# A change to a kernel

A Trainium2 kernel in raw Bass. Each change is traced through the code before it is run; then its result is given, and at the end why.

## The inputs

From the reference program:

~~~python
D_MODEL = 1024
BATCH = 1
SEQ = 512
DEPTH = 2
GRID_W = 64
CTX_LEN = 256
N_MIXERS = 2
NORM_EPS = 1e-6
DN_QK_HEADS = 8
DN_V_HEADS = 16
DN_HEAD_K = 128
DN_HEAD_V = 128
DN_KEY_DIM = DN_QK_HEADS * DN_HEAD_K
DN_VAL_DIM = DN_V_HEADS * DN_HEAD_V
DN_CONV_DIM = 2 * DN_KEY_DIM + DN_VAL_DIM
DN_CONV_K = 5
DN_CHUNK = 64
DN_IN_DIM = DN_CONV_DIM + DN_VAL_DIM + 4 * DN_V_HEADS
DT_MIN = 0.001
DT_MAX = 0.1
ATT_Q_HEADS = 8
ATT_KV_HEADS = 2
ATT_HEAD_DIM = 128
ATT_Q_DIM = ATT_Q_HEADS * ATT_HEAD_DIM
ATT_KV_DIM = ATT_KV_HEADS * ATT_HEAD_DIM
ATT_IN_DIM = ATT_Q_DIM + 2 * ATT_KV_DIM + ATT_Q_DIM
ATT_BLOCK = 128
ROPE_THETA = 10000.0
N_DN_LAYERS = (DEPTH + N_MIXERS - 1) // N_MIXERS
N_ATT_LAYERS = DEPTH // N_MIXERS
F32 = jnp.float32
DEPTH_2 = 1
N_MEM = 256
MAX_POS_OFFSET = 1024
BLOCK = 128
RMS_EPS = 1e-6
NEG_INF = -1e30
MLA_HEADS = 8
MLA_NOPE = 64
MLA_ROPE = 32
MLA_V = 64
MLA_QK_DIM = MLA_NOPE + MLA_ROPE
MLA_Q_RANK = 384
MLA_KV_RANK = 256
DIL_GROUPS = 3
def setup_inputs(seed=0):
    out = dict(first_inputs(seed))
    for name, value in second_inputs(seed + 1).items():
        if name != "x":
            out[name + "_2"] = value
    return out
def setup_inputs(seed=0):
    import zlib
    import numpy as np
    out = dict(_drawn_inputs(seed))
    spreads = {}
    factors = {'norm_g': 6.398,
     'dn_o_norm_g': 8.0,
     'att_q_norm_g': 8.0,
     'att_k_norm_g': 8.0,
     'mla_q_norm_2': 3.714,
     'g_mem_2': 3.301,
     'conv_b_2': 6.98}
    for name, (base, spread) in spreads.items():
        noise = np.random.default_rng([zlib.crc32(name.encode()), seed]).standard_normal(out[name].shape)
        drawn = base * np.exp(spread * noise) if base else spread * noise
        out[name] = __import__('jax').numpy.asarray(drawn.astype(out[name].dtype))
    for name, factor in factors.items():
        out[name] = (out[name] * factor).astype(out[name].dtype)
    return out
~~~

## The kernel

This version passes the check below. Parts that the changes do not touch are left out, as marked.

~~~python
import itertools
import math
from contextlib import ExitStack
import numpy as np
import concourse.bass as bass
from concourse import mybir
F32 = mybir.dt.float32
I32 = mybir.dt.int32
ALU = mybir.AluOpType
ACT = mybir.ActivationFunctionType
AX = mybir.AxisListType.X
MUL, ADD, SUB, MAX = ALU.mult, ALU.add, ALU.subtract, ALU.max
LN_SET = "natural_log_exp_and_others"
T_ALL, T_CTX, T_LAT = 768, 256, 512
# ... lines 15 to 28 left out
class Signals:
# ... lines 30 to 45 left out
    def mark(self, name, *which):
        return self.count((name, *which), self.engine + "_" + STAGE.get(name.split("_")[0], name.split("_")[0]), 1)
    def landed(self, name, *which):
        return self.count((name, *which), name, 16)
    def at(self, name, *which):
        if self.dry:
            return None, 0
        sem, value = self.events[(name, *which)]
        return self.sems[sem], value
class Issued:
    def then_inc(self, sem, by):
        return self
# ... lines 58 to 65 left out
    def wait_ge(self, sem, value):
        pass
class Line:
    def __init__(self, e):
        self.e, self.met = e, {}
    def wait_ge(self, sem, value):
        if self.met.get(id(sem), 0) < value:
            self.met[id(sem)] = value
            self.e.wait_ge(sem, value)
# ... lines 75 to 97 left out
def bc(ap, axis, shape):
    return ap.unsqueeze(axis).to_broadcast(shape)
# ... lines 100 to 176 left out
SEVEN = ("P1", "P2", "P6", "P5", "P7", "P3", "P4")
def dn_order():
    def project(j):
        return [("proj", j, n, part) for n in range(4) for part in range(4)]
    def conv(j, n, first=0, last=5):
        return [("conv", j, n, q) for q in range(first, last)]
    def unit(j, p, name):
        return [("pair", j, p, name, part) for part in range(2)]
# ... lines 185 to 193 stand in the diff
    yield from p[6:8]
    yield "ab", 0
    yield from conv(0, 1)
    yield from p[8:10]
    yield "ab", 1
    yield "silu", 0, 0, 1
    yield "norm_sq", 0, 0
    yield p[10]
    yield "ab", 2
    yield "norm", 0, 0
    yield p[11]
# ... lines 205 to 210 stand in the diff
    yield "kn", 0
# ... lines 212 to 222 stand in the diff
        def z_add(name):
# ... lines 224 to 237 stand in the diff
            if j:
                yield "zg", j - 1
            yield "silu", j, 2, 3
            yield from unit(k, 0, "P3")
            yield "solve", j, 1
            yield "pair_add", k, 0, "P3"
            yield from unit(k, 0, "P4")
# ... lines 245 to 248 left out
            yield from unit(k, 1, "P1") + unit(k, 1, "P2") + unit(k, 1, "P6")
            for i in range(9, 16):
                yield "solve", j, i
            yield from unit(k, 1, "P5")
            yield "solved", j
            yield "pair_add", k, 1, "P2"
            if j:
# ... lines 256 to 271 stand in the diff
                      [("norm_x", k, 0), ("norm", k, 1)] + zh[10:12],
                      z_add("P3") + zh[12:] + [("norm_x", k, 1)], []]
            if j == 0:
                behind = [[x for x in more if x not in z and x != ("pair_add", 0, 2, "P2")] for more in behind]
            if k == 7:
                behind[7] = [("silu", 7, 2, 3)]
        else:
            p = [("mod_k", n, x) for n in (4, 5) for x in range(8)][1:] + zh
            out = [("out", 0, k, (0, 1)) for k in DN_OUT[:14]]
            behind = [*(out[a:a + 2] for a in range(0, 14, 2)), []]
            behind[2] += [("zg", 7)]
# ... lines 283 to 288 stand in the diff
                yield "solve", 7, i
                yield from p[3 + i:4 + i] if i < 6 else p[2 * i - 3:2 * i - 1] if i < 13 else []
# ... lines 291 to 295 left out
                if i == 14:
                    yield "pair_add", 7, 2, "P2"
            yield "solved", 7
            yield "fin_y", 6
            yield "pair_add", 7, 2, "P5"
            yield from p[23:25]
            yield "pair_add", 7, 2, "P7"
            yield from p[25:27]
            yield "pair_add", 7, 2, "P3"
            yield from p[27:]
        for (what, size), more in zip(JOINS, behind):
            for g in range(3):
                yield what, size, j, g
# ... lines 309 to 320 stand in the diff
                within[s] = [out.pop(0)]
            for s in (1, 3):
                after[s] = [out.pop(0)]
        for s in range(6):
            yield "scan_s", j, s, 0
            yield "scan_s", j, s, 1
            yield from scale[s][:1]
            yield "scan_v", j, s, 0
            yield "scan_v", j, s, 1
            yield from scale[s][1:2]
            yield from within[s]
# ... lines 332 to 334 left out
            yield from scale[s][2:]
# ... lines 336 to 338 left out
            if (j, s) == (6, 0):
# ... lines 340 to 355 stand in the diff
        yield "osq", j
# ... lines 357 to 367 left out
    at, live, free, pending = 0, [], list(range(lanes)), []
# ... lines 369 to 385 left out
        while pending and not any(row is x for x in live for row in pending[0][1]):
# ... lines 387 to 395 left out
def gqa_order():
# ... lines 397 to 399 left out
    for i, s in enumerate(own):
# ... lines 401 to 403 left out
        if s[0] == "weights":
            row += 1
            now = min(len(beside), len(beside) * (i + 1) // till)
            if done < 16 <= now:
                yield from beside[done:16]
                yield "att_silu", 0
                silu, done, now = row, 16, max(now, 19)
            yield from beside[done:now]
            if now == len(beside) > done:
                yield "att_silu", 1
                silu = row
# ... lines 415 to 420 left out
def program(nc, D):
    ctx = ExitStack()
    with ctx:
        S = Signals(lambda name: ctx.enter_context(nc.semaphore(name)))
        at, mark, landed = S.at, S.mark, S.landed
        WORDS = 57232
        arena = ctx.enter_context(nc.sbuf_tensor("arena", [128, WORDS], F32))
        ps = ctx.enter_context(nc.psum_tensor("ps", [128, 8, 512], F32))
# ... lines 429 to 436 left out
        def K(name, a=0, b=None):
            lo, hi = CONST[name]
            return cst[:, lo + a:hi if b is None else lo + b]
# ... lines 440 to 442 left out
        ident, ones, eps = K("ident"), K("ones"), K("eps")
# ... lines 444 to 460 left out
        gt, beta, eg, neg_eg, bkdec, gl = (take(192) for _ in range(6))
# ... lines 462 to 464 left out
        o_ms, nbeta = take(12), take(192)
        at_Yf = top[0]
        Yf, PT, AT, Sst = take(6 * 512), take(6 * 512), take(6 * 512), take(512)
        at_XL = top[0]
        rr, vn, vd, qs = (take(512) for _ in range(4))
# ... lines 470 to 473 left out
        sqA, rsA = take(T_ALL), take(T_ALL)
# ... lines 475 to 648 left out
        def cols(x, c, d, h0, n=2):
            a = c * 32 + d * 16 + h0
            return x[:, a:a + n]
# ... lines 652 to 666 left out
            return x.rearrange("p (l m f) -> p m f l", m=4, f=4)
        def grouped(x, g):
# ... lines 669 to 675 stand in the diff
        def place(c, d, h):
            return c * 512 + h * 256 + d * 128
# ... lines 678 to 697 left out
                return [x[:, m * T_PAD:(m + 1) * T_PAD] for m in range(2)]
            return [raw_of(j, 2 * p + m)[:, 2:772] for m in range(2)]
# ... lines 700 to 706 stand in the diff
            return (0, 1, 7) if (j, p) == (7, 2) else PAIR_BANKS[p]
        PAIRS = [(1, 0)]
# ... lines 709 to 712 left out
        def partners(size, d):
            a = (size // 32) * 64 + d * 32
            return bc(K("join", a, a + 32).rearrange("p (b t) -> p b t", t=size), 1, [128, 4, 32 // size, size])
# ... lines 716 to 726 left out
        ROWS = slice(0, 96)
        SCAN = list(zip([0, 1, 2, 3, 4, 5], [1, 0, 5, 4, 3, 2]))
# ... lines 729 to 810 left out
        def sync_program(e):
# ... lines 812 to 820 left out
            def fetch(i):
# ... lines 822 to 830 left out
                if name == "br" and n:
                    e.wait_ge(*at("branch_pe", n - 1, 3))
                    e.dma_start(ring[s][:, 0:2048], parts[0]).then_inc(*landed("br_half", n))
                    e.wait_ge(*at("branch_pe", n - 1, 7))
                    a, parts = 2048, parts[1:]
                for p, part in enumerate(parts):
                    last = p == len(parts) - 1
                    e.dma_start(ring[s][:, a:a + part.shape[1]], part).then_inc(
                        *landed(f"ring{s}", name, n, *([] if last else [p])))
                    a += part.shape[1]
                held[s] = name, n
            def blocks_in(j):
                e.wait_ge(*at("blocks_out", j, 1, 6 if j else 7))
                if j:
                    e.wait_ge(*at("blocks_side", j, 7))
# ... lines 846 to 851 stand in the diff
                        *landed("inverses_out", j, n))
# ... lines 853 to 855 left out
                e.wait_ge(*at("inv_act", j, "turned"))
# ... lines 857 to 868 left out
            for i in range(ahead + 1):
                if i == ahead:
                    e.wait_ge(*at("mu0_u", 7))
                    for q, size in enumerate((16, 32)):
                        for n in range(3):
                            e.dma_start(joined[size][n], D["join"][q]).then_inc(*landed(f"in_joins{size}", n))
                fetch(i)
            for what, *which in dn_order():
                if what == "turn" and which == [7, 1]:
                    e.wait_ge(*at("v", 7, 1))
                    e.dma_start(ada_g, D["ada_w"][4]).then_inc(*landed("in_ada0", 1))
# ... lines 880 to 884 left out
                    fetch(ahead)
# ... lines 886 to 891 stand in the diff
                    for q in range(8):
                        block_out(e, which[0], 0, 2, q).then_inc(*landed("blocks_out", which[0], 0, q))
                elif what == "blocks":
                    for c in range(2, 6):
                        e.wait_ge(*at("inv_dve", which[0], c, "AT"))
                    for q in range(0, 8, 2 if which[0] else 1):
# ... lines 898 to 904 stand in the diff
                    result_in(0, 3, [arena[:, mark_raw:mark_raw + 6 * T_ALL]])
                elif what == "mod_k" and which == [5, 7]:
# ... lines 907 to 910 left out
                elif what == "x" and which[:3] == [32, 7, 0]:
                    fetch(DELTA + 1)
                    e.wait_ge(*at("inv_pe", 7, 2, "y", 16))
                    result_in(5, 6, [arena[:, at_joined:at_joined + 2 * T_ALL]])
                    h, x = (y.rearrange("p (k n) -> p k n", k=8) for y in (hT, D["xT"]))
                    e.dma_start(h[:, :, 256:768], x[:, :, 258:770]).then_inc(*landed("in_h", 0))
                    e.dma_start(h[:, :, 0:256], x[:, :, 0:256]).then_inc(*landed("in_h", 1))
                elif what == "solved":
# ... lines 919 to 921 left out
                    for q in range(8):
                        back_turned(e, which[0], q).then_inc(*landed("back_turned", which[0], q))
                    for q in range(0, 8, 2):
                        back(e, which[0], q).then_inc(*landed("back", which[0], q))
            e.wait_ge(*at("scan_o_pe", 7, 5))
            for n in range(3):
                if n == 2:
                    e.wait_ge(*at("fin_pe", 7))
                e.dma_start(ada1[n], D["ada_w"][6 + n]).then_inc(*landed(f"in_ada{n}", 2))
# ... lines 931 to 945 left out
        def tensor_program(e):
            S.of("pe")
            emptied = {b: None for b in range(8)}
            def take_banks(*banks):
                for b in banks:
                    if emptied[b]:
                        e.wait_ge(*at(*emptied[b]))
            def leave_banks(event, *banks):
                for b in banks:
                    emptied[b] = event
# ... lines 956 to 964 left out
            def mod_k(n, k):
# ... lines 966 to 1038 left out
            def ab(step):
                if step == 0:
                    w = slab("ab", 0)
                    e.wait_ge(*here("ab", 0))
# ... lines 1043 to 1049 left out
                    m.then_inc(*mark("ab_pe", "in"))
                    leave_banks(("ab_lg",), 4)
                elif step == 2:
                    e.wait_ge(*at("ab_g"))
                    take_banks(4, 5)
                    for d in range(2):
                        e.matmul(ps[:, 5, d * 96:d * 96 + 96].rearrange("p (c h) -> p c h", c=6),
                                 K("tri", d * 128, d * 128 + 128), gv[:, d], start=True, stop=True)
# ... lines 1058 to 1064 stand in the diff
                if part == 0:
                    e.wait_ge(*here("dn", j))
# ... lines 1067 to 1109 left out
            def turn(j, h):
                e.wait_ge(*at("silu", j, 2 + h))
                b, x = 0 if j == 7 else 2, conv_of(j, 2 + h)
                take_banks(b, b + 1)
                for c in range(6):
                    a = c * 128 + (4 if c >= 2 else 2)
                    m = e.transpose(ps[:, b + c // 4, (c % 4) * 128:(c % 4) * 128 + 128], x[:, a:a + 128], ident)
                m.then_inc(*mark("turn_pe", j, h))
                leave_banks(("v", j, h), b, b + 1)
            def kn(j):
                e.wait_ge(*at("qk", j, 1))
                take_banks(0, 1)
                for c in range(6):
                    m = e.transpose(ps[:, c // 4, (c % 4) * 128:(c % 4) * 128 + 128],
# ... lines 1124 to 1142 stand in the diff
                e.matmul(ps[:, b, 0:128], kc, kc, start=True, stop=True)
                e.matmul(ps[:, b, 128:256], kc, qc, start=True, stop=True).then_inc(*mark("inv_pe", j, c, "KK"))
                leave_banks(("inv_dve", j, c, "QK"), b)
            def turner(U):
                return cst[U, CONST["ident"][0] + U.start:CONST["ident"][0] + U.stop]
            def join_x(j, g):
                b = JOIN_BANKS[g]
                e.wait_ge(*at("inv_act", j, g, "y", 16))
# ... lines 1151 to 1154 left out
                m.then_inc(*mark("inv_pe", j, g, "x", 32))
                leave_banks(("inv_dve", j, g, "x", 32), b)
            def join_p(size, j, g):
# ... lines 1158 to 1160 left out
                else:
                    e.wait_ge(*at("inv_dve", j, g, "x", 32))
# ... lines 1163 to 1291 left out
            for what, *which in dn_order():
# ... lines 1293 to 1296 left out
                elif what == "ab":
                    ab(*which)
                elif what == "mod_k":
                    mod_k(*which)
# ... lines 1301 to 1305 left out
                    turn(*which)
                elif what == "kn":
# ... lines 1308 to 1315 stand in the diff
                    halves_x(*which[1:]) if which[0] == 64 else join_x(*which[1:])
                elif what == "p":
# ... lines 1318 to 1383 left out
            def rows(tag, what, lane, h, q, P, width, b, scores):
# ... lines 1385 to 1398 left out
            for what, *which in gqa_order():
# ... lines 1400 to 1422 left out
                elif what in ("scores", "weights", "turn_p"):
                    lane, h, q = which
# ... lines 1425 to 1539 left out
            for what, *which in lane_order(8, dilated(0)):
# ... lines 1541 to 1555 left out
                else:
                    lane, h, q = which
# ... lines 1558 to 1594 left out
            for g in range(3):
# ... lines 1596 to 1600 left out
                for what, *which in lane_order(4, dilated(g + 1) if g < 2 else memory()):
# ... lines 1602 to 1621 left out
                    else:
                        lane, h, q = which
# ... lines 1624 to 1650 left out
            for what, *which in after_mix:
# ... lines 1652 to 1657 left out
                elif what == "pv":
                    h, = which
                    P = PT_mem[h % 2].rearrange("p (c q) -> p c q", c=2)
# ... lines 1661 to 1669 left out
                elif what in ("scores", "weights", "turn_p"):
                    lane, h, q = which
# ... lines 1672 to 1743 left out
        def scalar_program(e):
            S.of("act")
            def copy(out, x, scale=None):
                if scale is None:
                    return e.activation(out, x, ACT.Copy)
                return e.activation(out, x, ACT.Copy, scale=scale)
# ... lines 1750 to 1784 left out
            e.activation(rstd0, rstd0, ACT.Exp, scale=-0.5).then_inc(*mark("mu0_r", 1))
            for n in (0, 2, 3):
                e.wait_ge(*at("mod_pe", n))
                copy(row[0:2, n * 512:(n + 1) * 512], ps[0:2, n % 2, :]).then_inc(*mark("mod_row", n))
            e.wait_ge(*at("mu0_u", 7))
            e.dma_start(dtb, D["dt_bias"].partition_broadcast(128)).then_inc(*landed("in_dtb"))
            e.dma_start(expa, D["a_log"].partition_broadcast(128)).then_inc(*landed("in_alog"))
            lgv = lg.rearrange("p (c a x) -> p c a x", c=6, a=2)
            tv = tmp.rearrange("p (c x) -> p c x", c=6)
            def dch(x):
                return x.rearrange("p (c d h) -> p d c h", c=6, d=2)
            def ab(step):
                if step == 0:
                    e.wait_ge(*at("ab_pe", "in"))
                    copy(lg, ps[:, 4, 0:384]).then_inc(*mark("ab_lg"))
                    e.wait_ge(*at("ab_lg"))
                    e.activation(tv, lgv[:, :, 0, :], ACT.Exp, scale=-1.0).then_inc(*mark("ab_eb"))
                    e.wait_ge(*at("in_alog"))
                    e.activation(expa, expa, ACT.Exp).then_inc(*mark("ab_ea"))
                elif step == 1:
# ... lines 1805 to 1807 left out
                    e.activation(tm2, tm2, ACT.Exp, scale=-1.0).then_inc(*mark("ab_sp", 1))
                    e.wait_ge(*at("ab_sp", 1))
# ... lines 1810 to 1821 stand in the diff
                e.wait_ge(*at("pads"))
                b1, b2 = PROJ0[n]
                copy(r[:, 260:772], ps[:, b1, :])
                copy(r[:, 2:258], ps[:, b2, 0:256]).then_inc(*mark("raw", j, n))
            def pair_snap(j, p, name):
                if name not in ("P1", "P6", "P7", "P4"):
                    return
# ... lines 1829 to 1836 stand in the diff
                elif j == 7:
# ... lines 1838 to 1841 left out
                copy(pair_half(j, p, place_), ps[:, pair_banks(j, p, name)[0], 0:HALF_PAD]).then_inc(*mark(f"pair_{event}", j, p))
            def silu(j, *tiles):
                if j >= 2:
                    e.wait_ge(*at("scan_o_pe", j - 2, 5))
                for n in tiles or range(4):
# ... lines 1847 to 1851 left out
                    e.wait_ge(*at("conv", j, n))
                    e.activation(o1, c[:, 2:258], ACT.Silu)
                    e.activation(o2, c[:, 260:772], ACT.Silu).then_inc(*mark("silu", j, n))
                e.preload_act_table_set(LN_SET)
            def norm(j, n):
                e.wait_ge(*at("nrm_pe", j, n))
                if n:
                    e.wait_ge(*at("qk", j, 0))
                elif j:
                    e.wait_ge(*at("qk", j - 1, 1))
                b = 6 if j else 0
                e.activation(rsA, psf[:, b * 512:b * 512 + T_ALL], ACT.Ln, bias=eps).then_inc(*mark("nrm_ln", j, n))
# ... lines 1864 to 1866 left out
                else:
                    m = e.activation(rsA, rsA, ACT.Exp, scale=-0.5)
                m.then_inc(*mark("nrm_r", j, n))
            def kn(j):
                e.wait_ge(*at("kn_pe", j))
                copy(kN[j % 2], psf[:, 0:T_ALL]).then_inc(*mark("kn", j))
            def zg(j):
                for event in ("c11", "c12", "c21", "c22"):
                    e.wait_ge(*at(f"pair_{event}", j, 2))
                e.activation(zg_of(j), zg_of(j), ACT.Silu).then_inc(*mark("z_silu", j))
# ... lines 1877 to 1902 stand in the diff
            def blocks(j):
                e.wait_ge(*at("blocks_in1", j))
                copy(Ab[ROWS, 256:512].rearrange("p (a b) -> p a b", b=16), turned(Ab[ROWS, 512:768])).then_inc(
                    *mark("inv_act", j, "blocks"))
            def solved(j):
                e.wait_ge(*at("solved", j))
                copy(Ab[ROWS, 512:768].rearrange("p (a b) -> p a b", b=16), turned(XT[ROWS, 0:256]))
                copy(XT[ROWS, 512:768].rearrange("p (a b) -> p a b", b=16), turned(XT[ROWS, 256:512])).then_inc(
                    *mark("inv_act", j, "turned"))
            def join_y(size, j, g):
                e.wait_ge(*at("inv_pe", j, g, "y", size))
# ... lines 1914 to 1919 left out
                m.then_inc(*mark("inv_act", j, g, "y", size))
            def halves_y(j, g):
                e.wait_ge(*at("inv_pe", j, g, "y", 64))
# ... lines 1923 to 1926 left out
                m.then_inc(*mark("inv_act", j, g, "y", 64))
# ... lines 1928 to 1930 left out
            def scan_s(j, s, d):
# ... lines 1932 to 1936 left out
                for h in range(2):
                    m = copy(un(qs, 2 * d + h), ps[:, 5 + 2 * d, h * 128:h * 128 + 128],
                             scale=cols(eg, SCAN[s][d], d, 2 * j + h, 1))
                m.then_inc(*mark("scan_qs", j, s, d))
            def scan_v(j, s, d):
# ... lines 1942 to 1944 left out
                for h in range(2):
                    m = copy(un(vn, 2 * d + h), ps[:, 4 + 2 * d, h * 128:h * 128 + 128],
                             scale=cols(beta, SCAN[s][d], d, 2 * j + h, 1))
# ... lines 1948 to 2057 left out
            def rows(tag, what, lane, h, q, P, small, width, b, es, out, freed, biased=False, den=None, nm=None):
# ... lines 2059 to 2070 left out
            for what, *which in gqa_order():
# ... lines 2072 to 2082 left out
                elif what in ("scores", "weights", "turn_p"):
                    lane, h, q = which
# ... lines 2085 to 2087 left out
            for n in range(8):
                o = hT[:, n * T_ALL + 256:(n + 1) * T_ALL]
                e.wait_ge(*at("att_out_ev", n))
                for v in range(2):
                    if n >= 3:
                        e.wait_ge(*at("fin_add", n - 2, v))
                    e.activation(squares2[n % 2][v] if n else (sumA, sumB)[v], o, ACT.Square,
                                 scale=V("final_g", n, n + 1) if v else 1.0).then_inc(*mark("fin_sq", n, v))
# ... lines 2096 to 2138 left out
            def snaps(tag, i, p, name):
# ... lines 2140 to 2143 left out
                place_, event = {"P1": (11, "snap1"), "P6": (12, "snap2"), "P7": (22, "snap3"), "P4": (21, "c21")}[name]
# ... lines 2145 to 2154 left out
            for what, *which in lane_order(8, dilated(0)):
                if what.startswith("dil"):
                    project_dilated(what, *which)
                elif what != "pv":
                    lane, h, q = which
# ... lines 2160 to 2181 left out
            for g in range(3):
                for what, *which in lane_order(4, dilated(g + 1) if g < 2 else memory()):
# ... lines 2184 to 2187 left out
                    elif what != "pv":
                        lane, h, q = which
# ... lines 2190 to 2195 left out
            def gate(br, p, name):
                n, out = 2 * p, seven_out("gate", br, p)
                if name in ("P1", "P6", "P7") and (br or p):
                    before = (br, n - 2) if p else (br - 1, 6)
# ... lines 2200 to 2203 left out
                bias = [V("b_gate", br * 8 + x, br * 8 + x + 1) for x in (n, n + 1)]
# ... lines 2205 to 2217 left out
            for what, *which in after_mix:
# ... lines 2219 to 2230 left out
                elif what in ("scores", "weights", "turn_p"):
                    lane, h, q = which
# ... lines 2233 to 2245 left out
            def up_tap(n):
# ... lines 2247 to 2254 left out
                e.activation(zb[n % 4], up[n % 4][:, 0:512], ACT.Identity, bias=V("conv_b", t, t + 1),
                             scale=V("conv_w", 3 * t, 3 * t + 1)).then_inc(*mark("up_tap", n))
# ... lines 2257 to 2280 left out
        def vector_program(e):
# ... lines 2282 to 2335 left out
            def ab(step):
# ... lines 2337 to 2356 left out
                    e.tensor_scalar(neg_eg, eg, -1.0, None, MUL).then_inc(*mark("ab_neg"))
            def pair_add(j, p, name):
                _, b, c = pair_banks(j, p, name)
                place_, bank, old, new = {"P2": (11, c, "snap1", "c11"), "P5": (12, b, "snap2", "u4"),
# ... lines 2361 to 2365 left out
            def conv(j, n, q):
                cw, r, o = V("conv", 5 * (4 * j + n), 5 * (4 * j + n) + 5), raw_of(j, n), conv_of(j, n)[:, 2:772]
                if q == 0:
                    if j:
                        for event in ("c21", "c22") if n % 2 else ("c11", "c12"):
                            e.wait_ge(*at(f"pair_{event}", j, n // 2))
                        e.wait_ge(*at("v", j - 1, 1))
                    else:
                        e.wait_ge(*at("raw", j, n))
                    e.wait_ge(*at("pads"))
                    e.tensor_scalar(o, r[:, 0:770], cw[:, 0:1], None, MUL).then_inc(*mark("tap", j, n, 0))
                else:
                    e.wait_ge(*at("tap", j, n, q - 1))
                    e.scalar_tensor_tensor(o, r[:, q:q + 770], cw[:, q:q + 1], o, MUL, ADD).then_inc(
                        *(mark("tap", j, n, q) if q < 4 else mark("conv", j, n)))
            def norm_sq(j, n):
                x = (qT, kT)[n][j % 2]
                e.wait_ge(*at("silu", j, n))
# ... lines 2384 to 2388 left out
            def norm_x(j, n):
                x = (qT, kT)[n][j % 2]
                e.wait_ge(*at("nrm_r", j, n))
                e.tensor_tensor(x, x, rsA, MUL).then_inc(*mark("qk", j, n))
            def turn(j, h):
                vv = vN[j % 2][:, 0:2 * T_ALL].rearrange("p (c h e) -> p c h e", c=6, h=2)
                e.wait_ge(*at("turn_pe", j, h))
# ... lines 2396 to 2409 stand in the diff
                e.wait_ge(*at("inv_act", j, c, "KB"))
                e.tensor_tensor(a, o, a, MUL).then_inc(*mark("inv_dve", j, c, "AT"))
            def pt(j, c):
                o = PT[:, c * 512:c * 512 + 512]
                e.wait_ge(*at("inv_dve", j, c, "AT"))
                e.wait_ge(*at("inv_dve", j, c, "QK"))
                e.tensor_tensor(pair(o), pair(o), bc(qk_of(c), 1, [128, 2, 2, 128]), MUL).then_inc(
                    *mark("inv_dve", j, c, "PT"))
            XT4 = XT[ROWS, 0:512].rearrange("p (d j k) -> p d j k", d=2, k=16)
            rows = Ab[ROWS, 0:512].rearrange("p (d k i) -> p d i k", d=2, i=16)
            def solve(j, i):
                t = tmp16[ROWS, 0:2 * i * i].rearrange("p (d j k) -> p d j k", d=2, k=i)
                if i == 1:
                    e.wait_ge(*at("blocks_in0", j))
                    e.wait_ge(*at("inv_act", j, "blocks"))
                    e.wait_ge(*at("unit"))
                else:
                    e.wait_ge(*at("solve", j, i - 1))
                e.tensor_tensor(t, XT4[:, :, 0:i, 0:i], bc(rows[:, :, i, 0:i], 2, [96, 2, i, i]), MUL).then_inc(
# ... lines 2429 to 2432 left out
            def join_x(j, g):
                e.wait_ge(*at("inv_pe", j, g, "x", 32))
                e.tensor_copy(XL[g], ps[:, JOIN_BANKS[g], :]).then_inc(*mark("inv_dve", j, g, "x", 32))
# ... lines 2436 to 2444 left out
                e.tensor_copy(XW[g][:, 0:256], ps[:, JOIN_BANKS[g], 0:256]).then_inc(*mark("inv_dve", j, g, "x", 64))
# ... lines 2446 to 2487 left out
            def sum_o(j):
# ... lines 2489 to 2601 left out
            def rows(tag, what, lane, h, q, P, small, width, b, es, bias=None, den=None, nm=None):
# ... lines 2603 to 2618 left out
            for what, *which in gqa_order():
# ... lines 2620 to 2634 left out
                elif what in ("scores", "weights", "turn_p"):
                    lane, h, q = which
# ... lines 2637 to 2819 left out
            for what, *which in after_mix:
# ... lines 2821 to 2834 left out
                elif what in ("scores", "weights", "turn_p"):
                    lane, h, q = which
# ... lines 2837 to 3098 left out
def layout(a):
    D = {}
# ... lines 3101 to 3114 left out
    conv = cw[:, order, :].transpose(2, 1, 0).reshape(128, 160)
# ... lines 3116 to 3160 left out
def kernel(**inputs):
    import concourse.bacc as bacc
    from concourse.bass_utils import run_bass_kernel_spmd
    arrays = layout({n: np.asarray(v) for n, v in inputs.items()})
    nc = bacc.Bacc("TRN2", target_bir_lowering=False, num_devices=1, dynamic_dma_scratch_size=256)
# ... lines 3166 to 3171 stand in the diff
    r = run_bass_kernel_spmd(nc, [{f"in_{n}": a for n, a in arrays.items()}], core_ids=[0])
    y = np.asarray(r.results[0]["out_y"])
    return np.ascontiguousarray(y.reshape(128, 8, 512).transpose(2, 1, 0)).reshape(1, 512, 1024)
~~~

## The check

Each version is built for the chip and then run in the instruction-level simulator with its race detector on. The run must end, and the outputs must be finite and agree with the reference within bounds. A version can fail by a data race, a semaphore race, a deadlock, NaN or inf, wrong values, a read of memory that it has not written, or a refusal by the build. The simulator fills memory that was never written with NaN and refuses most reads of bytes that still belong to an earlier tile.

## Change 1, to the kernel above

~~~diff
--- before.py
+++ after.py
@@ -185,9 +185,11 @@
     def norms(j, n):
         return [("norm_sq", j, n), ("norm", j, n), ("norm_x", j, n), ("turn", j, n)]
     def scaled(j, *chunks):
-        return [(what, j, c) for c in chunks for what in ("qk", "at")] + [("pt", j, c) for c in chunks]
+        return [(what, j, c) for c in chunks for what in ("qk", "at")]
+    def masked(j):
+        return [("pt", j, c) for c in (4, 2, 5, 0, 1, 3)]
     def grams(*chunks):
-        return [x for c in chunks for x in (("spread", 0, c), ("decay", 0, c))]
+        return [x for c in chunks for x in (("spread", 0, c), ("exp", 0, c))]
     p = project(0)
     yield from p[:6]
     yield from conv(0, 0)
@@ -205,6 +207,7 @@
     yield "norm_x", 0, 0
     yield "norm_sq", 0, 1
     yield "ab", 3
+    yield "ab", 4
     yield "norm", 0, 1
     yield p[12]
     yield "norm_x", 0, 1
@@ -212,11 +215,11 @@
     yield from grams(0, 1)
     yield p[13]
     z = unit(0, 2, "P1") + unit(0, 2, "P2")
-    yield from (("exp", 0, 0), ("exp", 0, 1), ("gram", 0, 0), ("gram", 0, 1), *scaled(0, 0), p[14], *scaled(0, 1))
-    yield from (*grams(4, 2), *conv(0, 2), p[15])
-    yield from (("exp", 0, 4), ("exp", 0, 2), ("gram", 0, 4), ("gram", 0, 2), *grams(3), *z[:1], *scaled(0, 4))
-    yield from (("exp", 0, 3), *scaled(0, 2), ("gram", 0, 3), *z[1:3], *scaled(0, 3), *grams(5), ("exp", 0, 5))
-    yield from (*z[3:], ("gram", 0, 5), *scaled(0, 5), *unit(1, 0, "P1"), *conv(0, 3), ("pair_add", 0, 2, "P2"))
+    yield from (("gram", 0, 0), ("gram", 0, 1), *scaled(0, 0), p[14], *scaled(0, 1))
+    yield from (*grams(4, 2), p[15])
+    yield from (("gram", 0, 4), ("gram", 0, 2), *grams(3), *z[:1], *scaled(0, 4))
+    yield from (*scaled(0, 2), ("gram", 0, 3), *z[1:3], *conv(0, 2, 0, 2), *scaled(0, 3), *grams(5), *conv(0, 2, 2, 3))
+    yield from (*z[3:], ("gram", 0, 5), *scaled(0, 5), ("pair_add", 0, 2, "P2"), *conv(0, 2, 3), *unit(1, 0, "P1"), *conv(0, 3, 0, 2))
     for j in range(8):
         k = j + 1
         zh = [x for name in SEVEN for x in unit(j, 2, name)]
@@ -224,14 +227,17 @@
             return [("pair_add", j, 2, name)]
         yield "clean", j
         if j < 7:
-            yield from unit(k, 0, "P2") + unit(k, 0, "P6")
+            yield from unit(k, 0, "P6") if j else unit(1, 0, "P2") + unit(1, 0, "P6")
             if j:
+                yield "sum_o", j - 1
                 yield "sum_sq", j - 1
             yield "pair_add", k, 0, "P2"
+            yield from [] if j else conv(0, 3, 2, 4)
             yield from unit(k, 0, "P5")
             yield "pair_add", k, 0, "P5"
             if j:
                 yield "gate_o", j - 1
+            yield from [] if j else conv(0, 3, 4)
             yield from unit(k, 0, "P7")
             yield "pair_add", k, 0, "P7"
             yield "blocks", j
@@ -256,16 +262,18 @@
                 yield "fin_y", j - 1
             yield "pair_add", k, 1, "P5"
             yield "turn", j, 0
+            yield from masked(j)[:2]
             yield from unit(k, 1, "P7")
             yield "turn", j, 1
             t = [x for n in range(4) for x in conv(k, n)]
-            yield from t[:2]
+            yield from masked(j)[2:3] + t[:1]
+            late = [] if j else masked(j)
             yield "pair_add", k, 1, "P7"
             yield from unit(k, 1, "P3")
             yield "pair_add", k, 1, "P3"
             yield from unit(k, 1, "P4")
-            yield from (zh[:2] if j else []) + t[2:6]
-            behind = [zh[2:3] + t[6:9], t[9:10] + [("silu", k, 0, 1)] + zh[3:5] + z_add("P2") + t[10:13],
+            yield from (zh[:2] if j else []) + late[3:4] + t[1:4]
+            behind = [zh[2:3] + late[4:5] + t[4:9], t[9:10] + [("silu", k, 0, 1)] + late[5:] + zh[3:5] + z_add("P2") + t[10:13],
                       zh[5:7] + t[13:15],
                       [("norm_sq", k, 0), ("norm_sq", k, 1)] + zh[7:8] + z_add("P5") + t[15:17],
                       t[17:] + [("norm", k, 0)] + zh[8:10] + z_add("P7"),
@@ -283,6 +291,7 @@
             yield from p[:4]
             yield "sum_sq", 6
             yield "gate_o", 6
+            yield from masked(7)
             yield "blocks", 7
             yield "zg", 6
             for i in range(1, 16):
@@ -309,12 +318,14 @@
             yield from more
         within, after, scale = ([[] for _ in range(6)] for _ in range(3))
         if j < 7:
-            within = [[("spread", k, 0)], [("spread", k, 3)], [("spread", k, 4), ("exp", k, 0), ("exp", k, 1)],
-                      [("spread", k, 2)], [("spread", k, 5)], [("gram", k, 4)]]
-            after = [[("spread", k, 1), ("kn", k)], [("decay", k, 0), ("decay", k, 1)],
-                     [("gram", k, 0), ("decay", k, 3)], [("gram", k, 1), ("decay", k, 4)],
-                     [("exp", k, 3), ("decay", k, 2), ("gram", k, 3), ("exp", k, 4)], []]
-            scale[3:] = scaled(k, 0), scaled(k, 1), scaled(k, 3)
+            within = [[], [("spread", k, 0)], [("exp", k, 0), ("exp", k, 1), ("spread", k, 3)], [("spread", k, 4)],
+                      [("spread", k, 2)], [("spread", k, 5), ("gram", k, 4)]]
+            after = [[("kn", k)], [("spread", k, 1)], [("gram", k, 0)], [("gram", k, 1)],
+                     [("exp", k, 3), ("gram", k, 3), ("exp", k, 4)], []]
+            if k < 7:
+                after[1] += unit(k + 1, 0, "P1")[:1]
+                after[2] += unit(k + 1, 0, "P1")[1:]
+            scale[3:] = (scaled(k, c) + ([("pt", k, c)] if k < 7 else []) for c in (0, 1, 3))
         else:
             out = [("out", 1, k, (0,)) for k in DN_OUT[:14]] + [("out", 1, k, (1,)) for k in DN_OUT[:14]]
             for s in range(6):
@@ -340,16 +351,14 @@
                 yield "turn", 7, 1
             yield from after[s]
         if j < 7:
-            yield "decay", k, 5
             yield "exp", k, 2
             yield "exp", k, 5
-            yield from scaled(k, 4)[:2]
-            yield "sum_o", j
-            yield from unit(k + 1, 0, "P1") if k < 7 else [("mod_k", 4, 0)]
+            yield from scaled(k, 4)
+            yield from [("sum_o", j)] if j == 6 else []
+            yield from unit(k + 1, 0, "P2") if k < 7 else [("mod_k", 4, 0)]
             yield "gram", k, 2
             yield "gram", k, 5
-            yield from scaled(k, 2, 5)[:4]
-            yield from (("pt", k, c) for c in (4, 2, 5))
+            yield from scaled(k, 2, 5)
             yield "blocks_out", k
         else:
             yield "sum_o", j
@@ -669,7 +678,8 @@
             if g < 2:
                 return x.rearrange("p (a c) -> p a c", a=4)
             return x.rearrange("p (m f l) -> p m f l", m=4, f=4)
-        GRAM = (0, 1, 1, 3, 0, 3)
+        def gram_bank(j, c):
+            return ((0, 1, 1, 3, 0, 3) if j == 7 else (0, 1, 0, 0, 1, 1))[c]
         PROJ0 = ((6, 7), (2, 3), (6, 7), (2, 3))
         OUT = ((0, 1), (3, 2), (4, 5))
         LEFT = (1, 1, 5, 4, 4, 5)
@@ -700,7 +710,7 @@
         def pair_half(j, p, place_):
             x, t = pair_tiles(j, p)[place_ // 10 - 1], place_ % 10 - 1
             return x[:, HALF_PAD * t:HALF_PAD * (t + 1)]
-        PAIR_BANKS = ((7, 6, 5), (1, 0, 7), (0, 1, 4))
+        PAIR_BANKS = ((3, 6, 5), (1, 0, 7), (0, 1, 4))
         def pair_banks(j, p, name):
             if (j, p) == (0, 2):
                 return 4, 0, 5 if name == "P2" else 1
@@ -846,6 +856,10 @@
                 for d, a in ((1, 512), (0, 0)):
                     e.dma_start(Ab[ROWS, a:a + 256], D["blocks"][0, j, :, :, d].rearrange("q c n -> (q c) n")).then_inc(
                         *landed(f"blocks_in{d}", j))
+            def rows_in(j, g):
+                a = j * 3072 + g * 1024
+                e.dma_start(AT[:, g * 1024:(g + 1) * 1024], D["gsum"][a:a + 1024].partition_broadcast(128)).then_inc(
+                    *landed(f"rows_in{g}", j))
             def inverses_out(j):
                 def out(plane, d, x, n):
                     e.dma_start(D["blocks"][plane, j, :, :, d].rearrange("q c n -> (q c) n"), x).then_inc(
@@ -886,6 +900,17 @@
                 elif what == "fin_y" and which[0] < 6:
                     e.wait_ge(*at("y", *which))
                     e.dma_start(D["scratch"][which[0]], oF).then_inc(*landed("y_out", *which))
+                elif what == "ab" and which == [4]:
+                    e.wait_ge(*at("ab_gt"))
+                    for a, n in ((0, 128), (128, 64)):
+                        e.dma_start(D["gsum"][a * 128:(a + n) * 128].rearrange("(r n) -> r n", n=128),
+                                    vd[0:n, a:a + 128]).then_inc(*landed("gsum_out", a))
+                    e.wait_ge(*at("gsum_out", 128))
+                    for g in range(3):
+                        rows_in(0, g)
+                elif what == "w" and which[1] < 7:
+                    e.wait_ge(*at("inv_pe", which[1], which[2], "w", 64))
+                    rows_in(which[1] + 1, which[2])
                 elif what == "gram" and which[1] == 1:
                     for c in range(2):
                         e.wait_ge(*at("inv_dve", which[0], c, "AT"))
@@ -898,7 +923,7 @@
                         block_out(e, which[0], 2, 6, q).then_inc(*landed("blocks_out", which[0], 1, q))
                     blocks_in(*which)
                     if which[0] == 7:
-                        e.wait_ge(*at("inv_dve", 7, 5, "PT"))
+                        e.wait_ge(*at("inv_dve", 7, 3, "PT"))
                         result_in(3, 4, [arena[:, at_sqA:at_sqA + 2 * T_ALL]])
                 elif what == "mod_k" and which == [4, 7]:
                     e.wait_ge(*at("mod_pe", 4))
@@ -1058,7 +1083,14 @@
                         e.matmul(ps[:, 5, 192 + d * 96:192 + d * 96 + 96].rearrange("p (c h) -> p c h", c=6),
                                  K("strict", d * 128, d * 128 + 128), gv[:, d], start=True, stop=True)
                     e.matmul(ps[:, 4, 0:192], ones, gt, start=True, stop=True).then_inc(*mark("ab_pe", "sums"))
-                    leave_banks(("ab_gl",), 4, 5)
+                    leave_banks(("ab_G",), 4)
+                    leave_banks(("ab_gl",), 5)
+                elif step == 4:
+                    e.wait_ge(*at("ab_G"))
+                    take_banks(4)
+                    e.transpose(ps[:, 4, 0:128], gt[:, 0:128], ident)
+                    e.transpose(ps[0:64, 4, 128:256], gt[:, 128:192], ident).then_inc(*mark("ab_pe", "rows"))
+                    leave_banks(("ab_gt",), 4)
             def proj(j, n, part):
                 wv = slab("dn", j).rearrange("p (k m) -> p k m", k=8)
                 b1, b2 = PROJ0[n]
@@ -1124,19 +1156,8 @@
                                     kT[j % 2][:, c * 128:c * 128 + 128], ident)
                 m.then_inc(*mark("kn_pe", j))
                 leave_banks(("kn", j), 0, 1)
-            def decay(j, c):
-                b = GRAM[c]
-                e.wait_ge(*at("spread", j, c))
-                take_banks(b)
-                for h in range(2):
-                    for d in range(2):
-                        a = place(c, d, h)
-                        m = e.matmul(ps[:, b, a - c * 512:a - c * 512 + 128], AT[:, a:a + 128],
-                                     K("tri", d * 128, d * 128 + 128), start=True, stop=True)
-                m.then_inc(*mark("inv_pe", j, c, "E"))
-                leave_banks(("inv_act", j, c, "E"), b)
             def gram(j, c):
-                b = GRAM[c]
+                b = gram_bank(j, c)
                 kc, qc = (x[j % 2][:, c * 128:c * 128 + 128] for x in (kT, qT))
                 e.wait_ge(*at("qk", j, 1))
                 take_banks(b)
@@ -1308,8 +1329,6 @@
                     kn(*which)
                 elif what == "pair":
                     pair_product(*which)
-                elif what == "decay":
-                    decay(*which)
                 elif what == "gram":
                     gram(*which)
                 elif what == "x":
@@ -1810,12 +1829,21 @@
                     e.activation(tm2, tm2, ACT.Ln, bias=K("ones", 0, 1), scale=1.0).then_inc(*mark("ab_sp", 2))
                 elif step == 3:
                     e.wait_ge(*at("ab_pe", "sums"))
+                    e.activation(gl, ps[:, 4, 0:192], ACT.Exp)
+                    for d in range(2):
+                        m = copy(gt.rearrange("p (j c h d) -> p d c j h", j=8, c=6, h=2)[:, d],
+                                 ps[:, 5, d * 96:d * 96 + 96].rearrange("p (c j h) -> p c j h", c=6, j=8))
+                    m.then_inc(*mark("ab_G"))
                     for d in range(2):
                         e.activation(dch(eg)[:, d], ps[:, 5, d * 96:d * 96 + 96].rearrange("p (c h) -> p c h", c=6),
                                      ACT.Exp)
-                        e.activation(dch(bkdec)[:, d],
-                                     ps[:, 5, 192 + d * 96:192 + d * 96 + 96].rearrange("p (c h) -> p c h", c=6), ACT.Exp)
-                    e.activation(gl, ps[:, 4, 0:192], ACT.Exp).then_inc(*mark("ab_gl"))
+                        m = e.activation(dch(bkdec)[:, d],
+                                         ps[:, 5, 192 + d * 96:192 + d * 96 + 96].rearrange("p (c h) -> p c h", c=6), ACT.Exp)
+                    m.then_inc(*mark("ab_gl"))
+                elif step == 4:
+                    e.wait_ge(*at("ab_pe", "rows"))
+                    copy(vd[:, 0:128], ps[:, 4, 0:128])
+                    copy(vd[0:64, 128:256], ps[0:64, 4, 128:256]).then_inc(*mark("ab_gt"))
             def proj(j, n):
                 r = raw_of(j, n)
                 e.wait_ge(*at("proj_pe", j, n))
@@ -1829,8 +1857,7 @@
                 place_, event = {"P1": (11, "snap1"), "P6": (12, "snap2"), "P7": (22, "snap3"), "P4": (21, "c21")}[name]
                 e.wait_ge(*at("pair_pe", j, p, name))
                 if p == 0:
-                    for n in range(2, 4):
-                        e.wait_ge(*at("conv", j - 1, n))
+                    e.wait_ge(*at("conv", j - 1, 1 + place_ // 10))
                 elif p == 1:
                     for n in range(2):
                         e.wait_ge(*at("silu", j - 1, n))
@@ -1877,26 +1904,26 @@
                 if j >= 6:
                     e.preload_act_table_set(LN_SET)
             def spread(j, c):
-                if j:
-                    e.wait_ge(*at("inv_pe", j - 1, c // 2, "w", 64))
-                else:
-                    e.wait_ge(*at("ab_neg"))
+                e.wait_ge(*at(f"rows_in{c // 2}", j))
                 for h in range(2):
                     for d in range(2):
-                        a = place(c, d, h)
-                        m = copy(AT[:, a:a + 128], K("strict", d * 128, d * 128 + 128), scale=cols(gt, c, d, 2 * j + h, 1))
+                        a, x = place(c, d, h), j * 24 + c * 4 + h * 2 + d
+                        m = e.activation(AT[:, a:a + 128], AT[:, a:a + 128], ACT.Relu, bias=gt[:, x:x + 1], scale=-1.0)
                 m.then_inc(*mark("spread", j, c))
             def exp(j, c):
-                e.wait_ge(*at("inv_pe", j, c, "E"))
+                e.wait_ge(*at("spread", j, c))
                 if j:
                     e.wait_ge(*at("scan_o_pe", j - 1, LEFT[c]))
-                e.activation(PT[:, c * 512:c * 512 + 512], ps[:, GRAM[c], :], ACT.Exp).then_inc(*mark("inv_act", j, c, "E"))
+                e.activation(PT[:, c * 512:c * 512 + 512], AT[:, c * 512:c * 512 + 512], ACT.Exp, scale=-1.0).then_inc(
+                    *mark("inv_act", j, c, "E"))
             def gram(j, c):
+                e.wait_ge(*at("ab_neg"))
+                e.wait_ge(*at("inv_act", j, c, "E"))
                 e.wait_ge(*at("inv_pe", j, c, "KK"))
                 for h in range(2):
                     for d in range(2):
                         a = place(c, d, h)
-                        m = copy(AT[:, a:a + 128], ps[:, GRAM[c], 0:128], scale=cols(nbeta, c, d, 2 * j + h, 1))
+                        m = copy(AT[:, a:a + 128], ps[:, gram_bank(j, c), 0:128], scale=cols(nbeta, c, d, 2 * j + h, 1))
                 m.then_inc(*mark("inv_act", j, c, "KB"))
             def turned(x):
                 return x.rearrange("p (a b) -> p b a", b=16)
@@ -2396,14 +2423,11 @@
                 a = 0 if j == 7 else 1024
                 e.tensor_copy(vv[:, :, h, :], psf[:, a:a + T_ALL].rearrange("p (c e) -> p c e", c=6)).then_inc(*mark("v", j, h))
             def qk_of(c):
-                lane = {0: 0, 1: 1, 3: 2, 4: 0, 2: 1, 5: 2}[c]
-                return rsA[:, 256 * lane:256 * lane + 256].rearrange("p (d s) -> p d s", d=2)
+                lane, x = {0: (0, rsA), 1: (1, rsA), 3: (2, rsA), 4: (0, sqA), 2: (1, sqA), 5: (2, sqA)}[c]
+                return x[:, 256 * lane:256 * lane + 256].rearrange("p (d s) -> p d s", d=2)
             def qk(j, c):
-                before = {4: 0, 2: 1, 5: 3}.get(c)
                 e.wait_ge(*at("inv_act", j, c, "KB"))
-                if before is not None:
-                    e.wait_ge(*at("inv_dve", j, before, "PT"))
-                e.tensor_tensor(qk_of(c), bc(ps[:, GRAM[c], 128:256], 1, [128, 2, 128]),
+                e.tensor_tensor(qk_of(c), bc(ps[:, gram_bank(j, c), 128:256], 1, [128, 2, 128]),
                                 K("tri").rearrange("p (d s) -> p d s", d=2), MUL).then_inc(*mark("inv_dve", j, c, "QK"))
             def at_(j, c):
                 a, o = AT[:, c * 512:c * 512 + 512], PT[:, c * 512:c * 512 + 512]
@@ -3166,6 +3190,7 @@
     D = {n: nc.dram_tensor(f"in_{n}", a.shape, mybir.dt.from_np(a.dtype), kind="ExternalInput").ap()
          for n, a in arrays.items()}
     D["blocks"] = nc.dram_tensor("blocks", _BLOCKS, F32, kind="Internal").ap()
+    D["gsum"] = nc.dram_tensor("gsum", (192 * 128,), F32, kind="Internal").ap()
     D["scratch"] = nc.dram_tensor("scratch", _SCRATCH, F32, kind="Internal").ap()
     D["out"] = nc.dram_tensor("out_y", (128, 4096), F32, kind="ExternalOutput").ap()
     program(nc, D)
~~~

### Trace

1. Hunks in order.
   - `dn_order` helpers: `scaled` loses `pt`, a new `masked(j)` lists `pt` for chunks 4,2,5,0,1,3, and `grams` becomes spread plus exp.
   - Prologue: adds `("ab", 4)`, splits conv (0,2) and (0,3), and moves pair_add (0,2,"P2").
   - Loop head: P2 leaves for j>0, and `sum_o(j-1)` arrives.
   - Middle of j: `masked(j)` is distributed. The j=7 branch takes `masked(7)`.
   - Scan lists: spreads, exps and grams are re-placed, P1(k+1) goes inside the scan, P2(k+1) after it.
   - `gram_bank`: banks (0,1,0,0,1,1) for j<7. `PAIR_BANKS[0]` goes from bank 7 to bank 3.
   - Sync: `rows_in`, `gsum_out`, and a new wait on PT(7,3).
   - PE: two transposes of `gt` in bank 4; `decay` is removed.
   - ACT: `gt` is rewritten, `vd` is filled, `spread` is Relu in AT, `exp` reads AT, and snap waits are narrowed.
   - DVE: `qk_of` uses `rsA` and `sqA`.
   - DRAM: `gsum`, 24576 words.

2. Is the arithmetic the same? The old exponent was sum over k of `strict[k,p]*g[k]*tri[k,f]`, which is G_f - G_p for f past p and 0 elsewhere. The new pair is `ACT.Relu, bias=gt[:, x:x+1], scale=-1.0` and then Exp with `scale=-1.0`, giving exp(-relu(G_p - G_f)). With g not positive, G falls along the direction, so valid entries give G_f - G_p and the rest give exp(0)=1, as before. The ACTIVATE order func(scale*in+bias) is the one the Trainium skill states in "ScalarE: Activation LUTs", and relu is filler in every table set there. The values agree.

3. Do the indices agree? ACT writes `gt` as `(j c h d)`, column x = 24j+4c+2h+d. Transposed row x goes to gsum word 128x = 3072j+512c+256h+128d. `rows_in(j,g)` reads from 3072j+1024g into `AT[:, g*1024:...]`, and `place` is 512c+256h+128d. For j=1, c=3, h=1, d=0: x=38 and word 4864; AT offset 1792 plus 3072 is 4864. The last slice ends at 7*3072+3072=24576, the exact size.

4. Is `gt` overwritten while still read? ACT waits `ab_pe sums`, set by the last matmul that reads `gt`, and matmuls complete in order. Bank 4 is left on `ab_G`, which the second `gt` copy raises, after the `gl` activation on the in-order ACT queue. PE step 4 waits `ab_G` and writes only bank 4; the remaining ACT reads are of bank 5, left on `ab_gl`. The second transpose writes 64 partitions, and `vd[0:64, 128:256]` matches it. Closed for the printed readers; the vector lines of `ab` are left out, including whether step 4 is inert there.

5. DMA ordering: the two `gsum_out` transfers share a semaphore. The only wait is on the second event, total 32, which needs both complete. The `rows_in` DMAs are issued after that wait. The `rows_in{g}` semaphores are separate per g, and j+1 is issued only after w(j,g), which follows spread(j) of that group. No early completion can stand in.

6. Can `rows_in(j+1,g)` overwrite AT still in use? Sync waits `inv_pe, j, g, "w", 64`, the same event that the old `spread` used before its own write to that group. Among the earlier AT readers are the block DMAs, and `blocks_in` waits their count before the solve that feeds the joins. The branch does not test size, and JOINS is left out. Eight `behind` entries fit one w of size 64 with the names seen.

7. ACT chain in AT: spread waits `rows_in`, exp waits `spread`, and gram waits `E` before writing KB over AT. For exp in PT, `LEFT`=(1,1,5,4,4,5) still covers the last use: chunk 3 is used at steps 3 and 4, chunk 2 at 2 and 5. `gram` also gained `ab_neg`, replacing the wait removed from spread. Closed.

8. Gram banks for k<7: gram 0 (bank 0), 1 (1), 3 (0), 4 (1), 2 (0), 5 (1). Gram 3 waits QK(k,0), yielded at s=3, before gram 3 at the end of s=4. Gram 4 at s=5 waits QK(k,1) from s=4. Gram 2 waits QK(k,3) from s=5. Gram 5 waits QK(k,4), yielded just before. Gram 3's KB needs exp 3, first in the same list. For k=7 the order is banks 0,1,3,0,1,3, also behind earlier QKs. No cycle. DVE's read of the bank waits KB, so ACT and DVE do not meet there.

9. Does every chunk get one `pt`? For j=0: 4,2 then 5, then `late[3:4]`=0, `late[4:5]`=1, `late[5:]`=3. For 1..6: 0,1,3 in the scan, 4,2,5 in the middle. For 7: all six in `masked(7)`. Conv slices t[:1], t[1:4], t[4:9], t[9:10] join without gap; (0,2) is 0-2, 2-3, 3-5 and (0,3) is 0-2, 2-4, 4-5.

10. `rsA` and `sqA` lifetime: the six masks now have distinct lanes, so the removed PT waits are not needed. The latest `pt` for j=0 is in behind[1], and `norm_sq(1,0)` is in behind[3] on the same DVE queue. ACT's `norm` waits `nrm_pe`, which depends on that square. For j=7, `result_in` over both buffers waits PT(7,3), the last one. Between qk and pt lie `osq`, `sum_sq` and `gate_o`; their bodies are left out, so a scratch use of `sqA` cannot be excluded.

11. Moved P1 and P2: P1(k+1) lands in bank 3, which the grams of k<7 no longer use, and `take_banks` guards it. Its snap waits conv(k,2), issued in the joins before the scan. P6 and P2 snap or add into tile 1, P7 and P4 into tile 2 behind conv(j-1,3). For j=0, conv (0,3) ends before P7. The tile mapping of `raw_of` is left out. Sync waits AT(k,1) at gram 1, so `dn` for k+1 must have been fetched earlier; the line that triggers the fetch is also left out.

12. For j=0..5, `sum_o(j)` now follows `osq(j)` and `clean(j+1)` in the list. DVE items ahead of it are the qk and at ops of 2 and 5, whose ACT grams precede `osq` on ACT, so an ACT `osq` waiting on `sum_o` would still be released. What `clean` writes is unseen.

13. Weighing: no printed line gives a certain fault. The riskiest new access is the DMA of rows over AT, closed by `e.wait_ge(*at("inv_pe", which[1], which[2], "w", 64))`. The remaining risk is a hidden scratch use (a race or wrong values) or a hidden fetch position (a hang). The forecast is that the version passes.

Verdict before the run: it passes the check (chance of passing: 75 in 100).

### Result

The version passed the check. It also gave the right result on a Trainium2 chip.

## Why change 1 passed

A near version failed with a semaphore race:

~~~text
SemaphoreRace: Activation (I-16034) waits for semaphore $113 rows_in >= 16, which can be met by SP (I-75) (incremented it to 16) and also by SP (I-77) (incremented it to 48): on hardware the wait may pass after either.
~~~

From that version to this one (the hunks that bear on the fault; 8 others are left out):

~~~diff
--- before.py
+++ after.py
@@ -857,5 +860,5 @@
                 a = j * 3072 + g * 1024
                 e.dma_start(AT[:, g * 1024:(g + 1) * 1024], D["gsum"][a:a + 1024].partition_broadcast(128)).then_inc(
-                    *landed("rows_in", j, g))
+                    *landed(f"rows_in{g}", j))
             def inverses_out(j):
                 def out(plane, d, x, n):
@@ -1903,5 +1905,5 @@
                     e.preload_act_table_set(LN_SET)
             def spread(j, c):
-                e.wait_ge(*at("rows_in", j, c // 2))
+                e.wait_ge(*at(f"rows_in{c // 2}", j))
                 for h in range(2):
                     for d in range(2):
~~~

The easiest place to break was the completion signal of the row DMAs. `rows_in(0, g)` is issued three times with no wait between, and each adds 16.

`landed` uses its first argument as the semaphore's name. In the near version `*landed("rows_in", j, g)` put all three on one semaphore, taking it to 16, 32 and 48. `spread` waited with `at("rows_in", j, c // 2)`. The message says that the Activation wait for `rows_in >= 16` can be met by I-75 (to 16) and by I-77 (to 48). These are likely the g=0 and g=2 loads of j=0. The Trainium skill's "DMA: Bandwidth & Descriptors" gives the rule: DMAs in flight on one semaphore can fill each other's count before the first has landed.

Here `*landed(f"rows_in{g}", j)` and `e.wait_ge(*at(f"rows_in{c // 2}", j))` give each group its own semaphore. Its next load is issued only after `e.wait_ge(*at("inv_pe", which[1], which[2], "w", 64))`, which follows the previous `spread` of that group. One load per semaphore is in flight.

`gsum_out` still shares one semaphore between two DMAs, but its only printed wait is for the second event, 32, which needs both.

The trace in hindsight. The forecast was right. Step 5 decided it: separate `rows_in{g}` semaphores, one load each in flight, and a full count of 32 on `gsum_out`. Recounted: word 4864 for j=1, c=3, h=1, d=0; the end at 24576; the gram banks; six `pt` per j. Steps 4, 6, 10, 11 and 12 rested partly on left-out lines: the vector `ab`, JOINS, the bodies of `osq`, `sum_sq` and `gate_o`, the tile mapping of `raw_of`, the `dn` fetch, and `clean`. The pass settles for the checker the doubts about a second `w` size, scratch use of `sqA`, the fetch position and the later `sum_o`. The chip gave the right result in the run reported.

To carry over. When a change splits a load into several DMAs issued back to back, check, for any wait for fewer than all of them, that each increment of its semaphore that it does not count is ordered after that wait or after the increments that it counts.
